# A change to a kernel

A Trainium2 kernel in raw Bass. Each change is traced through the code before it is run; then its result is given, and at the end why.

## The inputs

From the reference program:

~~~python
D_MODEL = 1024
BATCH = 1
SEQ = 256
DEPTH = 1
GRID_W = 64
CTX_LEN = 256
HG_HEADS = 4
HG_DK = 128
HG_DV = 128
GLA_HEADS = 4
GLA_DK = 64
GLA_DV = 128
GLA_GATE_RANK = 16
GLA_GATE_NORM = 16.0
HG_KW = HG_HEADS * HG_DK
HG_VW = HG_HEADS * HG_DV
GLA_KW = GLA_HEADS * GLA_DK
GLA_VW = GLA_HEADS * GLA_DV
D_MIX = HG_VW + GLA_VW
CHUNK = 64
PEER_HEADS = 8
PEER_NKEYS = 128
PEER_EXPERTS = PEER_NKEYS * PEER_NKEYS
PEER_DQ = 256
PEER_TOPK = 16
PEER_BLOCK = 128
ALPHA = (2.0 * DEPTH) ** 0.25
BETA = (8.0 * DEPTH) ** -0.25
EPS = 1e-6
LB_FLOOR = 1e-30
IN_SPLITS = (HG_KW, HG_KW, HG_KW, HG_VW, HG_VW, GLA_KW, GLA_KW, GLA_VW, GLA_VW, GLA_GATE_RANK, GLA_GATE_RANK)
D_IN = sum(IN_SPLITS)
IN_SPLIT_POINTS = [int(p) for p in np.cumsum(IN_SPLITS)[:-1]]
DEPTH_2 = 2
Q_BLOCK = 128
D_MIX_2 = D_MODEL
LRU_WIDTH = D_MIX_2 // 2
LRU_BLOCKS = 8
LRU_BLOCK_W = LRU_WIDTH // LRU_BLOCKS
CONV_W = 4
RG_C = 8.0
ATTN_WIDTH = D_MIX_2 - LRU_WIDTH
DIFF_HEADS = 4
DIFF_DH = DIFF_VDIM // 2
def setup_inputs(seed=0):
    out = dict(first_inputs(seed))
    for name, value in second_inputs(seed + 1).items():
        if name != "x":
            out[name + "_2"] = value
    return out
def setup_inputs(seed=0):
    import zlib
    import numpy as np
    out = dict(_drawn_inputs(seed))
    spreads = {}
    factors = {'ctx': 3.005,
     'c_ctx': 3.117,
     'b_ada': 3.127,
     'b_gk': 8.0,
     'hg_norm': 8.0,
     'gla_norm': 8.0,
     'ln1_g_2': 3.965,
     'ln2_g_2': 2.983,
     'gate_a_b_2': 8.0,
     'gate_x_b_2': 8.0,
     'lam_q1_2': 8.0,
     'lam_k1_2': 4.793,
     'lam_k2_2': 3.232,
     'subln_g_2': 8.0,
     'final_g_2': 2.889}
    for name, (base, spread) in spreads.items():
        noise = np.random.default_rng([zlib.crc32(name.encode()), seed]).standard_normal(out[name].shape)
        drawn = base * np.exp(spread * noise) if base else spread * noise
        out[name] = __import__('jax').numpy.asarray(drawn.astype(out[name].dtype))
    for name, factor in factors.items():
        out[name] = (out[name] * factor).astype(out[name].dtype)
    return out
~~~

## The kernel

This version passes the check below. Parts that the changes do not touch are left out, as marked.

~~~python
import math
from contextlib import ExitStack
import numpy as np
import concourse.bass as bass
from concourse import mybir
F32 = mybir.dt.float32
F32R = mybir.dt.float32r
I32 = mybir.dt.int32
U32 = mybir.dt.uint32
BF16 = mybir.dt.bfloat16
ALU = mybir.AluOpType
ACT = mybir.ActivationFunctionType
# ... lines 13 to 15 left out
C = D // P
# ... lines 17 to 28 left out
HEADS = 8
# ... lines 30 to 40 left out
EXPERTS = 8
# ... lines 42 to 54 left out
    at, out = 0, {}
# ... lines 56 to 63 left out
        self.sem = sem
        self.base = 0
    def at(self, k):
        return self.base + k
# ... lines 68 to 76 left out
class Core:
    def __init__(self, nc, ctx):
# ... lines 79 to 83 left out
        self.slot = [ctx.enter_context(nc.sbuf_tensor(f"slot{u}", [P, C, P], F32)) for u in range(U)]
        self.landed = [self.count(f"tile_landed_{u}") for u in range(U)]
# ... lines 86 to 88 left out
    def sb(self, ctx, name, shape, dt=F32):
        return ctx.enter_context(self.nc.sbuf_tensor(name, shape, dt))
# ... lines 91 to 109 left out
    used, free = core.tiles_used, core.bank_free
# ... lines 111 to 113 left out
        def _(sp):
            if rounds > 1:
                with sp.Fori(1, rounds) as i:
                    for u in range(U):
                        sp.wait_ge(used.sem, used.at(1 - U) + i * U + u)
                        core.load_tile(sp, u, tiles(i * U + u))
            for u in range(U):
                sp.wait_ge(used.sem, used.at(T - U + u + 1))
                if next_tiles is not None:
                    core.load_tile(sp, u, next_tiles(u))
        @block.tensor
        def _(pe):
            with pe.Fori(0, rounds) as i:
                for u in range(U):
                    pe.wait_ge(core.landed[u].sem, core.landed[u].at(16) + i * 16)
                    pe.wait_ge(free.sem, free.at(u + 1) + i * U)
                    products(pe, i * U + u, u).then_inc(used.sem, 1)
        @block.vector
        def _(dve):
            with dve.Fori(0, rounds) as i:
                for u in range(U):
                    dve.wait_ge(used.sem, used.at(u + 1) + i * U)
                    evacuate(dve, i * U + u, u).then_inc(free.sem, 1)
# ... lines 137 to 145 left out
class Halver:
    def __init__(self, core, ctx, name, places=None):
        self.core = core
        if places is None:
            places = tuple(core.sb(ctx, f"{name}_tile_{part}", [P, 2, C, P], F32R) for part in ("high", "low"))
        self.tile_hi, self.tile_lo = places
        self.hi_ready, self.lo_ready, self.hi_used, self.moving_split, self.low_split = (
            core.count(n) for n in ("tile_high_ready", "tile_low_ready", "tile_high_used", "moving_high", "moving_low"))
    def credit(self, act):
        act.sem_inc(self.hi_used.sem, 2)
        act.sem_inc(self.lo_ready.sem, 2)
    def high(self, act, place, i):
        core, u = self.core, place % U
# ... lines 159 to 162 left out
    def lower(self, dve, place, i):
        core, slot = self.core, self.core.slot[place % U]
# ... lines 165 to 170 left out
        core, nc, skip = self.core, self.core.nc, not (opens and closes)
# ... lines 172 to 181 left out
    def reload(self, sp, place, i, tile):
        sp.wait_ge(self.lo_ready.sem, self.lo_ready.at(place - 1) + i * 4)
        self.core.load_tile(sp, place % U, tile)
    def split_high(self, act, split):
        for c in range(C):
            self.core.nc.scalar.activation(split.high[:, c, :], split.source[:, c, :], ACT.Copy).then_inc(self.moving_split.sem, 1)
# ... lines 188 to 199 left out
    used, free = core.tiles_used, core.bank_free
# ... lines 201 to 203 left out
    cut = lambda t: (lambda c: t[:, c, lo:lo + n])
    with core.nc.Block() as block:
        @block.sync
        def _(sp):
            if rounds > 1:
                with sp.Fori(1, rounds) as i:
                    for u in range(U):
                        halver.reload(sp, u, i, tiles(i * U + u))
            if next_tiles is not None:
                for u in range(U):
                    halver.reload(sp, T + u, 0, next_tiles(u))
        @block.scalar
        def _(act):
            halver.credit(act)
            if fresh:
                halver.split_high(act, split)
            with act.Fori(0, rounds) as i:
                for u in range(U):
                    halver.high(act, u, i)
        @block.tensor
        def _(pe):
            if fresh:
                pe.wait_ge(halver.low_split.sem, halver.low_split.at(C))
            with pe.Fori(0, rounds) as i:
                for u in range(U):
                    pe.wait_ge(free.sem, free.at(u + 1) + i * U)
                    halver.products(pe, u, i, lambda c: core.bank[u][:, 0:n], cut(split.high), cut(split.low), True, True)
# ... lines 231 to 270 left out
        def _(pe):
            if centre:
                for c in range(C):
                    last = nc.tensor.matmul(mean[:, 0:n], core.avg[:], x[:, c, 0:n], start=(c == 0), stop=(c == C - 1))
                last.then_inc(mean_ready.sem, 1)
            for c in range(C):
                pe.wait_ge(squared.sem, squared.at(c + 1))
                last = nc.tensor.matmul(var[:, 0:n], core.avg[:], sq[:, c, 0:n], start=(c == 0), stop=(c == C - 1))
            last.then_inc(var_ready.sem, 1)
        @block.vector
        def _(dve):
            steps = Steps(dve, own)
            if centre:
                dve.wait_ge(mean_ready.sem, mean_ready.at(1))
                for c in range(C):
                    nc.vector.tensor_tensor(xc[:, c, 0:n], x[:, c, 0:n], mean[:, 0:n], ALU.subtract)\
                        .then_inc(centred.sem, 1)
            dve.wait_ge(std_ready.sem, std_ready.at(1))
            if centre:
                dve.wait_ge(centred.sem, centred.at(C))
            steps.then(nc.vector.reciprocal(rstd[:, 0:n], std[:, 0:n]))
            for lo, hi, gain, shift in groups:
                for c in range(C):
                    nc.vector.scalar_tensor_tensor(out[:, c, lo:hi], src[:, c, lo:hi], gain[:, c:c + 1],
                                                   rstd[:, lo:hi], ALU.mult, ALU.mult).then_inc(scaled.sem, 1)
        @block.scalar
        def _(act):
            for c in range(C):
                if centre:
                    act.wait_ge(centred.sem, centred.at(c + 1))
                nc.scalar.activation(sq[:, c, 0:n], src[:, c, 0:n], ACT.Square).then_inc(squared.sem, 1)
            act.wait_ge(var_ready.sem, var_ready.at(1))
            nc.scalar.activation(std[:, 0:n], var[:, 0:n], ACT.Sqrt, bias=core.col("eps", 0)).then_inc(std_ready.sem, 1)
            k = 0
            for lo, hi, gain, shift in groups:
                for c in range(C):
                    k += 1
                    if shift is not None:
                        act.wait_ge(scaled.sem, scaled.at(k))
                        nc.scalar.activation(out[:, c, lo:hi], out[:, c, lo:hi], ACT.Identity, bias=shift[:, c:c + 1])\
                            .then_inc(shifted.sem, 1)
# ... lines 312 to 318 left out
    shifted.passed(sum(C for g in groups if g[3] is not None))
def kernel_program(nc, a):
    with ExitStack() as ctx:
        core = Core(nc, ctx)
        vec = core.sb(ctx, "vec", [P, NVEC])
        const = core.sb(ctx, "const", [P, 4, P])
        core.avg = core.sb(ctx, "avg", [P, P])
        core.avg_head = core.sb(ctx, "avg_head", [P, P])
        core.zeros = core.sb(ctx, "zeros", [P, P])
        core.vcols = lambda name: vec[:, COLS[name][0]:COLS[name][0] + COLS[name][1]]
        core.col = lambda name, j: vec[:, COLS[name][0] + j:COLS[name][0] + j + 1]
        core.ident = const[:, 0, :]
        core.rot = const[:, 1, :]
        core.iota = const[:, 2, :]
        core.before = const[:, 3, :]
        core.x1 = core.sb(ctx, "x1", [P, C, N])
        core.mod = core.sb(ctx, "mod", [P, 48, 2])
        core.mod2 = core.sb(ctx, "mod2", [P, DEPTH_2 * 48, 1])
        core.c2s = core.sb(ctx, "c2s", [P, C, 1])
        core.gain = core.sb(ctx, "gain", [P, DEPTH_2, 2, C])
        core.rate = core.sb(ctx, "lru_rate", [P, DEPTH_2, 2, 4])
        first_mixer(core, a, vec, const)
        retrieval(core, a)
        core.h = core.sb(ctx, "h", [P, C, N])
# ... lines 343 to 351 left out
def front(core, ctx, a, vec, const):
# ... lines 353 to 356 left out
    high, low, tile_hi, tile_lo = 0, 16, 32, 40
    Z, LA, ZT, K, Q, H, LAT, MASK, ACC, SMALL = 48, 72, 96, 114, 138, 144, 160, 168, 172, 176
    V = tile_hi
    def at(name, kb, shape, dt=F32):
        return nc.alloc_sbuf_tensor_at(name, shape, dt, offset=arena + int(kb * KB))
# ... lines 362 to 379 left out
    RING = 12
# ... lines 381 to 406 left out
    HALVED = 12
# ... lines 408 to 414 left out
    S = core.count
# ... lines 416 to 426 left out
    hi_ready, lo_ready, hi_used, used, emptied = (S(n) for n in (
# ... lines 428 to 454 left out
    flat = lambda t: t[:].rearrange("p t n -> p (t n)")
# ... lines 456 to 461 left out
    with nc.Block() as block:
        @block.sync
        def _(sp):
# ... lines 465 to 486 left out
            for n in range(SLOTS, T):
                if n < SLOTS + HALVED:
                    sp.wait_ge(lo_ready.sem, n - SLOTS + 1)
# ... lines 490 to 515 left out
        def _(act):
            def tile_high(n):
                u = n % SLOTS
                act.wait_ge(core.landed[u].sem, 16 * (n // SLOTS + 1))
                if n >= 2:
                    act.wait_ge(hi_used.sem, n - 1)
                    act.wait_ge(lo_ready.sem, n - 1)
                nc.scalar.activation(w_hi[:, n % 2], core.slot[u][:], ACT.Copy).then_inc(hi_ready.sem, 1)
# ... lines 524 to 608 left out
            for k in range(2):
                nc.scalar.activation(mod_rows[:, 0, 512 * k:512 * k + 512], core.bank[k][:, :], ACT.Copy).then_inc(rows_kept.sem, 1)
            act.wait_ge(ada_used.sem, 4)
            nc.scalar.activation(mod_rows[:, 1, 0:512], core.bank[2][:, :], ACT.Copy).then_inc(rows_kept.sem, 1)
# ... lines 613 to 648 left out
            nc.scalar.activation(as_grid(h_cols[:]), swap_grid(h[:, :, NC:L]), ACT.Copy).then_inc(turned.sem, 1)
# ... lines 650 to 681 left out
        def _(dve):
            def tile_low(n):
                if n >= 2:
                    dve.wait_ge(used.sem, n - 1)
                dve.wait_ge(hi_ready.sem, n + 1)
                nc.vector.tensor_tensor(w_lo[:, n % 2], core.slot[n % SLOTS][:], w_hi[:, n % 2].bitcast(F32), ALU.subtract).then_inc(lo_ready.sem, 1)
# ... lines 688 to 712 left out
            def log_sigmoid(g):
                dve.wait_ge(g_soft.sem, g + 1)
                zz, ll = (hg(z, g), hg(la, g)) if g < 2 else (gla(z), gla(la))
                nc.vector.scalar_tensor_tensor(ll, zz, 0.0, soft_t[g][:], ALU.min, ALU.subtract).then_inc(g_ls.sem, 1)
                dve.wait_ge(g_ls.sem, g + 1)
                if g < 2:
                    nc.vector.tensor_tensor(zz, ll, zz, ALU.subtract).then_inc(g_diff.sem, 1)
# ... lines 720 to 737 left out
            def gap(l):
# ... lines 739 to 742 left out
                nc.vector.tensor_tensor(blocks(flat(df), hh), blocks(bf, hh), mid, ALU.subtract).then_inc(gaps.sem, 1)
                mid = blocks(bb, hh)[:, :, hh:hh + 1].broadcast_to([P, 6 * N // (2 * hh), 2 * hh])
                nc.vector.tensor_tensor(blocks(flat(db), hh), blocks(bb, hh), mid, ALU.subtract).then_inc(gaps_b.sem, 1)
            def sides(l):
# ... lines 747 to 749 left out
                for out, src, f, side in ((ql, flat(q), df, 1), (ql, flat(q), db, 0), (kl, kf, df, 0), (kl, kb, db, 1)):
                    nc.vector.tensor_tensor(halves(flat(out), hh)[:, :, side, :], halves(src, hh)[:, :, side, :],
                                            halves(flat(f), hh)[:, :, side, :], ALU.mult).then_inc(sided.sem, 1)
# ... lines 753 to 801 left out
            nc.vector.tensor_tensor(lb_gap, log_1mlb, log_lb, ALU.subtract).then_inc(bound.sem, 1)
# ... lines 803 to 806 left out
            for c in range(C):
                nc.vector.tensor_tensor(x[:, c, :], x[:, c, :], core.bank[4][:, :], ALU.subtract).then_inc(centred.sem, 1)
# ... lines 809 to 827 left out
            for c in range(C + 1):
# ... lines 829 to 832 left out
                if c > 0:
                    dve.wait_ge(h_high.sem, 2 * c)
                    dve.wait_ge(h_made.sem, 2 * c)
                    nc.vector.tensor_tensor(h_lo[:, c - 1, :], h[:, c - 1, :], h_hi[:, c - 1, :].bitcast(F32), ALU.subtract).then_inc(h_low.sem, 1)
# ... lines 837 to 876 left out
            nc.vector.tensor_tensor(flat(kl), kf, kb, ALU.add).then_inc(sided.sem, 1)
# ... lines 878 to 921 left out
        def _(pe):
# ... lines 923 to 945 left out
            def tile(n):
                out = tile_bank(n)[:, :]
                pe.wait_ge(hi_ready.sem, n + 1)
# ... lines 949 to 952 left out
                last.then_inc(hi_used.sem, 1)
                pe.wait_ge(lo_ready.sem, n + 1)
# ... lines 955 to 957 left out
            def first_pair():
                pe.wait_ge(hi_ready.sem, 2)
                pe.wait_ge(lo_ready.sem, 1)
                for c in range(C):
                    pe.wait_ge(h_low.sem, c + 1)
                    for n in range(2):
                        nc.tensor.matmul(core.bank[n][:, :], w_hi[:, n, c, :], h_hi[:, c, :], start=(c == 0), stop=False)
                        last = nc.tensor.matmul(core.bank[n][:, :], w_hi[:, n, c, :], h_lo[:, c, :], start=False, stop=False)
                        if c == C - 1:
                            last.then_inc(hi_used.sem, 1)
# ... lines 968 to 971 left out
                pe.wait_ge(lo_ready.sem, 2)
# ... lines 973 to 975 left out
            def whole_tile(n):
                u, w, bank = n % SLOTS, TILES[n], tile_bank(n)
                pe.wait_ge(core.landed[u].sem, 16 * (n // SLOTS + 1))
# ... lines 979 to 1135 left out
class CentredParts:
    def __init__(self, core, ctx_sb, name, x, out, gain, shift, banks):
        self.core, self.x, self.out, self.gain, self.shift = core, x, out, gain, shift
# ... lines 1139 to 1152 left out
    def vector(self, dve):
        nc = self.core.nc
        dve.wait_ge(self.mean_ready.sem, self.mean_ready.at(1))
        for c in range(C):
            nc.vector.tensor_tensor(self.xc[:, c, :], self.x[:, c, :], self.mean, ALU.subtract).then_inc(self.centred.sem, 1)
# ... lines 1158 to 1178 left out
def mixer_to_query(core, a, mix, h, within, halver, split, qt, keys):
# ... lines 1180 to 1190 left out
    loaded, late_loaded, doubled, used, added = core.count("residual_loaded"), core.count("late_out_loaded"), core.count("residual_scaled"), core.tiles_used, core.count("residual_gated")
# ... lines 1192 to 1200 left out
    with nc.Block() as block:
        @block.sync
        def _(sp):
            sp.dma_start(xl[:], a["x"][:, :, NC:L]).then_inc(loaded.sem, 16)
            sp.dma_start(keys[:], a["keys"]).then_inc(keys_loaded.sem, 16)
            for t in range(U, C):
                sp.dma_start(tile[t][:].rearrange("p c m -> p (c m)"), a["w_out"][t]).then_inc(late_loaded.sem, 16)
            for u in range(U):
                sp.wait_ge(used.sem, out_used(u + 1))
                core.load_tile(sp, u, a["w_query"][u])
            with sp.Fori(1, rounds) as i:
                for u in range(U):
                    halver.reload(sp, u, i, a["w_query"][i * U + u])
            for u in range(U):
                halver.reload(sp, T + u, 0, a["peer_u"][u])
        @block.tensor
        def _(pe):
# ... lines 1218 to 1220 left out
            def project_two():
                for u in range(2):
                    pe.wait_ge(free.sem, free.at(u + 1))
                    pe.wait_ge(halver.hi_ready.sem, halver.hi_ready.at(u + 1))
                    pe.wait_ge(halver.lo_ready.sem, halver.lo_ready.at(u + 3))
                for c in range(C):
                    pe.wait_ge(halver.low_split.sem, halver.low_split.at(c + 1))
                    for u in range(2):
                        out = core.bank[u][:, 0:N]
                        nc.tensor.matmul(out, halver.tile_hi[:, u, c, :], split.high[:, c, :], start=(c == 0), stop=False)
                        high = nc.tensor.matmul(out, halver.tile_hi[:, u, c, :], split.low[:, c, :], start=False, stop=False)
                        low = nc.tensor.matmul(out, halver.tile_lo[:, u, c, :], split.high[:, c, :], start=False, stop=(c == C - 1))
                        if c == C - 1:
                            high.then_inc(halver.hi_used.sem, 1)
# ... lines 1235 to 1238 left out
            for t in range(C):
                if t < U:
                    pe.wait_ge(core.landed[t].sem, core.landed[t].at(0))
# ... lines 1242 to 1265 left out
        def _(act):
            act.wait_ge(loaded.sem, loaded.at(16))
            for t in range(C):
                nc.scalar.activation(xl[:, t, :], xl[:, t, :], ACT.Copy, scale=ALPHA).then_inc(doubled.sem, 1)
            halver.credit(act)
# ... lines 1271 to 1288 left out
        def _(dve):
# ... lines 1290 to 1292 left out
            def low(c):
                dve.wait_ge(two.shifted.sem, two.shifted.at(c + 1))
                nc.vector.tensor_tensor(split.low[:, c, :], h[:, c, :], split.high[:, c, :].bitcast(F32), ALU.subtract).then_inc(halver.low_split.sem, 1)
# ... lines 1296 to 1306 left out
            for c in range(C):
                nc.vector.tensor_tensor(two.xc[:, c, :], core.x1[:, c, :], two.mean, ALU.subtract).then_inc(two.centred.sem, 1)
# ... lines 1309 to 1333 left out
    for u in range(U):
        core.landed[u].passed(16 * rounds)
# ... lines 1336 to 1374 left out
def early_bank(core, n):
    return core.bank[4 + n % 4][:, 0:N]
def choose(core, a, split, qt, keys, picked, stage, early, within):
    nc = core.nc
    ordinals = within(114, "ordinals", [P, TOPK, TOPK * HEADS], BF16)
    halver = Halver(core, None, "early", tuple(within(kb, f"early_tile_{part}", [P, 2, C, P], F32R) for kb, part in ((0, "high"), (8, "low"))))
    places = iter([33, 73])
    at, names = 0, {}
    sets = []
    for tt in range(2):
        at = next(places)
        names = {}
        for name, shape, dt in (("s", [P, 16, P], F32), ("s_rest", [P, 16, P], F32), ("v", [P, HEADS, 2, TOPK], F32), ("vi", [P, HEADS, 2, TOPK], U32),
                                ("vif", [P, 2, TOPK, HEADS], BF16), ("cand", [P, HEADS, 10, 8], F32), ("cand_rest", [P, HEADS, 10, 8], F32),
                                ("top", [P, HEADS, TOPK], F32), ("pos", [P, HEADS, TOPK], U32), ("rc", [P, 2, HEADS, TOPK], U32),
                                ("rcf", [P, 2, TOPK * HEADS], F32), ("last_row", [P, TOPK * HEADS], F32), ("abf", [P, 2, TOPK * HEADS], BF16),
                                ("hit", [P, TOPK, TOPK, HEADS], BF16), ("out", [P, 3, HEADS, TOPK], F32), ("tot", [P, HEADS], F32)):
            names[name] = within(at, f"{name}_{tt}", shape, dt)
            at += max(0.25, math.prod(shape[1:]) * (2 if dt is BF16 else 4) / 1024)
        sets.append(names)
    loaded, scored, own, expd, ready, turned, kept, scores_kept = (
        core.count(x) for x in ("keys_loaded", "keys_scored", "choose_vector_steps", "choice_exp", "choice_ready",
                                "choice_turned", "choice_kept", "scores_kept"))
# ... lines 1398 to 1406 stand in the diff
    with nc.Block() as block:
        @block.sync
        def _(sp):
            def store(n):
# ... lines 1411 to 1418 stand in the diff
                store(n)
        @block.tensor
        def _(pe):
            def scores(tt):
                for g in range(4):
                    for j in range(4):
                        t = 4 * g + j
                        last = nc.tensor.matmul(core.bank[4 * (1 - tt) + g][:, j * P:j * P + P], qt[:, t, tt * P:tt * P + P], keys[:, t % 2, :],
                                                start=True, stop=True)
                    last.then_inc(scored.sem, 1)
            def dot(n):
                if n < 4:
# ... lines 1431 to 1438 stand in the diff
                    last = nc.tensor.matmul(early_bank(core, n), slot(n)[:, c, :], split.source[:, c, :], start=(c == 0), stop=(c == C - 1))
                last.then_inc(used.sem, 1)
            def split_dot(k, out):
                pe.wait_ge(halver.hi_ready.sem, halver.hi_ready.at(k + 1))
                for c in range(C):
                    nc.tensor.matmul(out, halver.tile_hi[:, k % 2, c, :], split.high[:, c, :], start=(c == 0), stop=False)
                    last = nc.tensor.matmul(out, halver.tile_hi[:, k % 2, c, :], split.low[:, c, :], start=False, stop=False)
                last.then_inc(halver.hi_used.sem, 1)
                pe.wait_ge(halver.lo_ready.sem, halver.lo_ready.at(k + 3))
                for c in range(C):
                    last = nc.tensor.matmul(out, halver.tile_lo[:, k % 2, c, :], split.high[:, c, :], start=False, stop=(c == C - 1))
                last.then_inc(used.sem, 1)
# ... lines 1451 to 1454 left out
                for j in range(3):
                    last = nc.tensor.transpose(core.bank[tt][:, j * P:j * P + P], sets[tt]["out"][:, j, :, :].rearrange("p h k -> p (h k)"), core.ident)
                last.then_inc(turned.sem, 1)
            pe.wait_ge(loaded.sem, loaded.at(16))
            scores(0)
            scores(1)
            for n in range(TE):
                dot(n)
                if n == TURN_AFTER:
                    turn(0)
            turn(1)
# ... lines 1466 to 1489 stand in the diff
                nc.vector.tensor_tensor(cand[:, :, 2:9, :], v[:, :, 0, 1:8].rearrange("p h (k o) -> p h k o", o=1).broadcast_to([P, HEADS, 7, 8]),
# ... lines 1491 to 1497 stand in the diff
                steps.then(nc.vector.tensor_copy(rcf[:].rearrange("p w (k h) -> p w k h", h=HEADS), rc[:].rearrange("p w h k -> p w k h")))
                row, place = rcf[:, 0, :], rcf[:, 1, :]
                nc.vector.scalar_tensor_tensor(last_row[:], row, 9.0, place, ALU.is_equal, ALU.mult)
                nc.vector.tensor_scalar(abf[:, 0, :], row, 1.0, 0.0, ALU.subtract, ALU.max)
                steps.then(nc.vector.tensor_scalar(abf[:, 1, :], row, 1.0, 8.0, ALU.is_equal, ALU.mult))
# ... lines 1503 to 1508 stand in the diff
                    steps.then(nc.vector.tensor_tensor(hit[:], hit[:], vif[:, w].rearrange("p n (o h) -> p n o h", o=1).broadcast_to([P, TOPK, TOPK, HEADS]),
                                                       ALU.mult))
# ... lines 1511 to 1522 stand in the diff
                dve.wait_ge(turned.sem, turned.at(tt + 1))
                nc.vector.tensor_copy(picked[:, :, tt * P:tt * P + P], core.bank[tt][:, 0:3 * P].rearrange("p (j n) -> p j n", n=P))\
                    .then_inc(kept.sem, 1)
# ... lines 1526 to 1567 stand in the diff
        count.passed(k)
    for u in range(U):
        core.landed[u].passed(16 * (TE // U))
    for k in range(STAGES):
        stored[k].passed(16 * len(range(k, TE, STAGES)))
n_own = []
def spread_weights(core, ctx, a, h, picked, picked_room, weights, stage, early):
    nc = core.nc
    B = 4
    W = 4
    G = 16
# ... lines 1579 to 1585 left out
    used, geled = core.tiles_used, core.count("early_gelu")
# ... lines 1587 to 1592 left out
    with nc.Block() as block:
        @block.sync
        def _(sp):
            def store(i, r):
                sp.wait_ge(geled.sem, geled.at(r + 1) + i * STAGES)
                sp.dma_start(early[:, bass.ds(i * (STAGES * N) + (EARLY_IN_CHOICE + r) * N, N)], stage[:, r, :]).then_inc(stored[r].sem, 16)
            with sp.Fori(0, R - 1) as i:
                for r in range(STAGES):
                    sp.wait_ge(used.sem, used.at(r + 1) + i * STAGES)
                    core.load_tile(sp, r, a["peer_u"][i * STAGES + (EARLY_IN_CHOICE + STAGES + r)])
                    store(i, r)
            for r in range(STAGES):
                sp.wait_ge(used.sem, used.at(EARLY_IN_SPREAD - STAGES + r + 1))
                core.load_tile(sp, r, a["peer_v"][r])
                store(R - 1, r)
        @block.vector
        def _(dve):
            dve.sem_inc(made.sem, W)
            nc.vector.tensor_scalar(minus, picked[:, 2, :], -1.0, None, ALU.mult).then_inc(negated.sem, 1)
            with dve.Fori(0, R) as i:
                for k in range(G):
                    w, t0 = k % W, i * (G * B) + k * B
                    dve.wait_ge(made.sem, made.at(k + 1) + i * G)
                    nc.vector.tensor_tensor(one_a[:, w], iota_b, first_keys(t0), ALU.is_equal).then_inc(marked.sem, 1)
                    for j in range(B - 1):
                        nc.vector.tensor_scalar(one_b[:, w, j, :], core.iota, picked[:, 1, bass.ds(t0 + j, 1)],
                                                picked[:, 2, bass.ds(t0 + j, 1)], ALU.is_equal, ALU.mult).then_inc(marked.sem, 1)
        @block.scalar
        def _(act):
# ... lines 1622 to 1642 left out
            for q in range(G * R):
# ... lines 1644 to 1649 left out
                nc.scalar.activation(weights[:, q * B:q * B + B, :], core.bank[k % W][:, :].rearrange("p (b n) -> p b n", n=P), ACT.Copy)\
# ... lines 1651 to 1654 left out
        def _(pe):
            def dot_part(i, m):
                r, c = m // C, m % C
                if c == 0:
                    pe.wait_ge(core.landed[r].sem, core.landed[r].at(16) + i * 16)
                    pe.wait_ge(geled.sem, geled.at(r + 1 - STAGES) + i * STAGES)
                last = nc.tensor.matmul(core.bank[4 + r][:, 0:N], core.slot[r][:, c, :], h[:, c, :], start=(c == 0), stop=(c == C - 1))
# ... lines 1662 to 1678 left out
    for r in range(STAGES):
        core.landed[r].passed(16 * R)
# ... lines 1681 to 1688 left out
def experts(core, ctx, a, weights, split, side, early):
# ... lines 1690 to 1696 left out
    used = core.tiles_used
    geled, weighed, weigh_steps, act_high = (core.count(n) for n in ("expert_gelu", "expert_weighed", "weigh_steps", "act_high_made"))
    halver = Halver(core, ctx, "expert")
# ... lines 1700 to 1702 left out
    S = DEPTH_2 * 6
# ... lines 1704 to 1714 left out
    with nc.Block() as block:
# ... lines 1716 to 1759 left out
        def _(pe):
            def dot(place, i, w):
                halver.products(pe, place, i, lambda c: core.bank[w][:, 0:N], lambda c: split.high[:, c, :], lambda c: split.low[:, c, :], True, True)
            def add(place, i, w, stop=False):
                v_hi, v_lo = (t[:, place % 2].rearrange("p (b c) m -> p b (c m)", b=2) for t in (halver.tile_hi, halver.tile_lo))
                tokens = lambda t, tt: t[:, w, tt * P:tt * P + P]
                pe.wait_ge(halver.hi_ready.sem, halver.hi_ready.at(place + 1) + i * 4)
# ... lines 1767 to 1771 left out
                last.then_inc(halver.hi_used.sem, 1)
                pe.wait_ge(halver.lo_ready.sem, halver.lo_ready.at(place + 3) + i * 4)
# ... lines 1774 to 1831 left out
        def _(act):
# ... lines 1833 to 1835 left out
            def act_to_high(w, n, i=0):
                act.wait_ge(weigh_steps.sem, weigh_steps.at(n + 1) + i)
                nc.scalar.activation(act_hi[:, w, :], act_g[:, w, :], ACT.Copy).then_inc(act_high.sem, 1)
# ... lines 1839 to 1890 left out
        def _(dve):
# ... lines 1892 to 1897 left out
            def act_to_low(w, n, i=0):
                dve.wait_ge(act_high.sem, act_high.at(n + 1) + i)
                nc.vector.tensor_tensor(act_lo[:, w, :], act_g[:, w, :], act_hi[:, w, :].bitcast(F32), ALU.subtract).then_inc(weighed.sem, 1)
# ... lines 1901 to 2022 left out
class NormParts:
    def __init__(self, core, ctx, name, x, out, gain, shift, bank, room, halver=None, split=None, splits=0):
        self.core, self.x, self.out, self.gain, self.shift, self.var = core, x, out, gain, shift, bank[:, 0:N]
        self.halver, self.split, self.splits = halver, split, splits
# ... lines 2027 to 2048 left out
    def low(self, dve, c):
        nc, split, halver = self.core.nc, self.split, self.halver
        dve.wait_ge(self.scaled.sem, self.scaled.at(c + 1))
        dve.wait_ge(halver.moving_split.sem, halver.moving_split.at(self.splits + c + 1))
        nc.vector.scalar_tensor_tensor(split.low[:, c, :], self.out[:, c, :], self.shift[:, c:c + 1], split.high[:, c, :].bitcast(F32),
                                       ALU.add, ALU.subtract).then_inc(halver.low_split.sem, 1)
# ... lines 2055 to 2059 left out
    def scalar(self, act, between=None):
# ... lines 2061 to 2081 left out
        self.core, self.x, self.first, self.gate, self.products = core, x, first, gate, products
# ... lines 2083 to 2094 left out
class FromExperts:
    def __init__(self, core, x, first, room):
        self.core, self.x, self.first = core, x, first
# ... lines 2098 to 2107 left out
        core, nc = self.core, self.core.nc
# ... lines 2109 to 2126 left out
    def vector(self, dve):
        core, nc, x = self.core, self.core.nc, self.x
# ... lines 2129 to 2136 left out
        for c in range(C):
            nc.vector.tensor_tensor(x[:, c, :], x[:, c, :], core.bank[4][:, 0:N], ALU.subtract).then_inc(self.centred.sem, 1)
# ... lines 2139 to 2155 left out
        core, nc = self.core, self.core.nc
# ... lines 2157 to 2163 left out
    def scalar(self, act):
        core, nc, x = self.core, self.core.nc, self.x
        for half in range(2):
            out, bank = self.part(0, half)
            nc.scalar.activation(out, bank, ACT.Copy).then_inc(self.kept_0.sem, 1)
# ... lines 2169 to 2187 left out
class Positions:
    def __init__(self, core, ctx, a, cos, sin, hide, lam, room):
        self.core, self.a, self.cos, self.sin, self.hide, self.lam = core, a, cos, sin, hide, lam
# ... lines 2191 to 2196 left out
    def sync(self, sp):
        a, sem = self.a, self.loaded.sem
        sp.dma_start(self.row[:], a["pos"].rearrange("(o n) -> o n", o=1).broadcast_to([P, N])).then_inc(sem, 16)
# ... lines 2200 to 2217 left out
        for tt in range(2):
# ... lines 2219 to 2245 left out
def mix_layer(core, ctx, a, l, x, mods, cos, sin, hide, lam, next_tiles, router, split, halver):
# ... lines 2247 to 2270 left out
    pos = Positions(core, ctx, a, cos, sin, hide, lam, s[:, 8:16, :]) if l == 0 else None
# ... lines 2272 to 2274 left out
    HALVED = EARLY_SPLIT + MIDDLE_SPLIT + [n for n in range(T) if 4 <= ORDER[n] < 8]
    K = len(HALVED)
    RING = [k for k in range(K) if HALVED[k] not in (2, 3)]
# ... lines 2278 to 2280 left out
    tile_hi = lambda k: halver.tile_hi[:, RING.index(k) % 2] if k in RING else spare[HALVED[k] - 2][:]
    tile_lo = lambda k: halver.tile_lo[:, RING.index(k) % 2] if k in RING else spare[HALVED[k]][:]
# ... lines 2283 to 2290 left out
    used = core.tiles_used
# ... lines 2292 to 2295 left out
    with nc.Block() as block:
# ... lines 2297 to 2316 left out
        def _(pe):
            def pair():
                for c in range(C):
                    pe.wait_ge(halver.low_split.sem, halver.low_split.at(C + c + 1))
                    for u in range(2):
# ... lines 2322 to 2325 left out
                        if c == C - 1:
                            high.then_inc(halver.hi_used.sem, 1)
# ... lines 2328 to 2339 left out
            def tile(n):
# ... lines 2341 to 2346 left out
                pe.wait_ge(core.landed[u].sem, core.landed[u].at(16 * (n // U + 1)))
# ... lines 2348 to 2458 left out
            if ahead:
                for u in range(2):
                    pe.wait_ge(halver.hi_ready.sem, halver.hi_ready.at(u + 1))
                    pe.wait_ge(halver.lo_ready.sem, halver.lo_ready.at(u + 3))
# ... lines 2463 to 2470 left out
        def _(act):
            def tile_high(k):
                n = HALVED[k]
                u = n % U
                act.wait_ge(core.landed[u].sem, core.landed[u].at(16 * (n // U + 1)))
                if previous(k) is not None:
                    act.wait_ge(high_used.sem, high_used.at(previous(k) + 1))
                    act.wait_ge(low_made.sem, low_made.at(previous(k) + 1))
                nc.scalar.activation(tile_hi(k), core.slot[u][:], ACT.Copy).then_inc(high_made.sem, 1)
            def next_high(u):
                act.wait_ge(used.sem, used.at(T))
                act.wait_ge(core.landed[u].sem, core.landed[u].at(16 * (T // U + 1)))
                nc.scalar.activation(halver.tile_hi[:, u], core.slot[u][:], ACT.Copy).then_inc(halver.hi_ready.sem, 1)
            def activations_high(first_chunk, last_chunk):
                for c in range(first_chunk, last_chunk):
                    nc.scalar.activation(split.high[:, c, :], h[:, c, :], ACT.Copy).then_inc(halver.moving_split.sem, 1)
# ... lines 2487 to 2549 left out
            for g in range(H):
                act.wait_ge(flipped.sem, flipped.at(g + 1))
                nc.scalar.activation(pt[:, g], core.bank[g][:, :].rearrange("p (k n) -> p k n", n=N), ACT.Copy).then_inc(flip_kept.sem, 1)
# ... lines 2553 to 2568 left out
        def _(dve):
            flat = lambda t: t[:].rearrange("p t n -> p (t n)")
            both = lambda t: t[:].rearrange("p (o n) -> p o n", o=1).broadcast_to([P, 2, N])
            def tile_low(k):
                dve.wait_ge(high_made.sem, high_made.at(k + 1))
                if previous(k) is not None:
                    dve.wait_ge(used.sem, used.at(HALVED[previous(k)] + 1))
                nc.vector.tensor_tensor(tile_lo(k), core.slot[HALVED[k] % U][:], tile_hi(k).bitcast(F32), ALU.subtract).then_inc(low_made.sem, 1)
# ... lines 2577 to 2614 left out
            def finish(g):
                dve.wait_ge(expd.sem, expd.at(4 * g + 4))
                four, rest = tot[:, 4 * g:4 * g + 4], tot[:, 4 * g + 2:4 * g + 4]
                nc.vector.reciprocal(four, four).then_inc(finished.sem, 1)
                dve.wait_ge(finished.sem, finished.at(4 * g + 1))
                nc.vector.tensor_scalar(rest, rest, lam[:, l], None, ALU.mult).then_inc(finished.sem, 1)
# ... lines 2621 to 2624 left out
                for tt in range(2):
                    j = 4 * g + tt
                    dve.wait_ge(finished.sem, finished.at(4 * g + 3 + tt))
                    nc.vector.scalar_tensor_tensor(s[:, j, :], s[:, j, :], tot[:, j:j + 1], s[:, j + 2, :], ALU.mult, ALU.subtract).then_inc(mixed.sem, 1)
# ... lines 2629 to 2652 left out
            nc.vector.tensor_tensor(flat(i_), flat(i_), flat(conv), ALU.mult).then_inc(lru_in.sem, 1)
# ... lines 2654 to 2659 left out
            nc.vector.scalar_tensor_tensor(flat(r), flat(a2), 1.0, flat(th), ALU.add, ALU.mult).then_inc(lru_ready.sem, 1)
# ... lines 2661 to 2668 left out
            nc.vector.tensor_tensor(flat(i_), flat(i_), flat(r), ALU.mult).then_inc(lru_in.sem, 1)
# ... lines 2670 to 2681 left out
            nc.vector.tensor_tensor(mix[:, 0:T4, :].rearrange("p t n -> p (t n)"), flat(conv), flat(gy), ALU.mult).then_inc(lru_mixed.sem, 1)
# ... lines 2683 to 2716 left out
def feed_forward(core, ctx, gu, down, next_tiles, split, halver):
# ... lines 2718 to 2722 left out
    used, free = core.tiles_used, core.pair_free
# ... lines 2724 to 2726 left out
    with nc.Block() as block:
        @block.sync
        def _(sp):
            with sp.Fori(1, R1) as i:
                for u in range(U):
                    halver.reload(sp, u, i, gu[u % 2, i * 2 + u // 2])
            with sp.Fori(0, R2) as i:
                for u in range(U):
                    halver.reload(sp, U * R1 + u, i, down[i * U + u])
            for u in range(U):
                halver.reload(sp, U * R + u, 0, next_tiles(u))
        @block.tensor
        def _(pe):
            zero_banks(core, pe, range(4, 8))
            def gate_and_up(i, start):
                for u in range(start, U):
                    if u % 2 == 0:
                        pe.wait_ge(free.sem, free.at(u // 2 + 1) + i * 2)
                    halver.products(pe, u, i, lambda c: core.bank[u][:, 0:N], lambda c: split.high[:, c, :], lambda c: split.low[:, c, :],
                                    True, True)
            gate_and_up(0, 2)
            with pe.Fori(1, R1) as i:
                gate_and_up(i, 0)
            with pe.Fori(0, R2) as i:
                for u in range(U):
                    pe.wait_ge(ready.sem, ready.at(u + 1) + i * U)
                    part = lambda t: t[:, bass.ds(i * U + u, 1), :].rearrange("p o n -> p (o n)")
                    halver.products(pe, U * R1 + u, i, lambda m: core.bank[4 + m // 2][:, (m % 2) * N:(m % 2) * N + N],
                                    lambda m: part(hid_hi), lambda m: part(hid_lo), False, False)
        @block.scalar
        def _(act):
            def silu(w, i):
                act.wait_ge(used.sem, used.at(2 * w + 1) + i * U)
                nc.scalar.activation(sg[:, w, :], core.bank[2 * w][:, 0:N], ACT.Silu).then_inc(silued.sem, 1)
            def round_(place, i, before, here, start=0):
                for u in range(start, U):
                    halver.high(act, place + u, i)
                    if u == 1 and before is not None:
                        silu(1, before)
                    if u == 3 and here:
                        silu(0, i)
            round_(0, 0, None, True, 2)
            with act.Fori(1, R1) as i:
                round_(0, i, i - 1, True)
            round_(U * R1, 0, R1 - 1, False)
            with act.Fori(1, R2) as i:
                round_(U * R1, i, None, False)
        @block.vector
        def _(dve):
            def hidden(w, i):
# ... lines 2777 to 2783 left out
                nc.vector.tensor_tensor(lo, whole[:, w, :], hi.bitcast(F32), ALU.subtract).then_inc(ready.sem, 1)
# ... lines 2785 to 2805 left out
def routed_feed_forward(core, ctx, a, x, gate):
# ... lines 2807 to 2810 left out
    lg, top, idx, idf = sb("logits", [P, 2, EXPERTS]), sb("route_top", [P, 2, 8]), sb("route_idx", [P, 2, 8], U32), sb("route_idf", [P, 2, 8])
# ... lines 2812 to 2846 left out
    hi_ready, lo_ready, used = core.count("wide_high_ready"), core.count("wide_low_ready"), core.count("wide_used")
# ... lines 2848 to 3227 left out
        at, n = COLS[name]
# ... lines 3229 to 3256 left out
    at = np.cumsum([0, 512, 512, 512, 512, 512, 256, 256, 512, 512, 16, 16])
# ... lines 3258 to 3297 left out
~~~

## The check

Each version is built for the chip and then run in the instruction-level simulator with its race detector on. The run must end, and the outputs must be finite and agree with the reference within bounds. A version can fail by a data race, a semaphore race, a deadlock, NaN or inf, wrong values, a read of memory that it has not written, or a refusal by the build. The simulator fills memory that was never written with NaN and refuses most reads of bytes that still belong to an earlier tile.

## Change 1, to the kernel above

~~~diff
--- before.py
+++ after.py
@@ -1398,9 +1398,9 @@
     used, geled = core.tiles_used, core.count("early_gelu")
     stored = [core.count(f"early_stored_{k}") for k in range(STAGES)]
     TE = EARLY_IN_CHOICE
-    EXP_AFTER = (12, 26)
-    TURN_AFTER = 16
-    K = (TE + 1) // 2
+    EXP_AFTER = (11, 25)
+    TURN_AFTER = 15
+    K = TE // 4
     slot = lambda n: core.slot[n % U]
     def landed(engine, n):
         engine.wait_ge(core.landed[n % U].sem, core.landed[n % U].at(16 * (n // U + 1)))
@@ -1411,8 +1411,8 @@
                 sp.wait_ge(geled.sem, geled.at(n + 1))
                 sp.dma_start(early[:, n * N:n * N + N], stage[:, n % STAGES, :]).then_inc(stored[n % STAGES].sem, 16)
             for n in range(TE):
-                if n % 2 == 0:
-                    sp.wait_ge(halver.lo_ready.sem, halver.lo_ready.at(n // 2 + 3))
+                if n % 4 == 0:
+                    sp.wait_ge(halver.lo_ready.sem, halver.lo_ready.at(n // 4 + 3))
                 else:
                     sp.wait_ge(used.sem, used.at(n + 1))
                 core.load_tile(sp, n % U, a["peer_u"][n + 4] if n + 4 < TE + 3 else a["peer_v"][3])
@@ -1431,8 +1431,8 @@
                     pe.wait_ge(scores_kept.sem, scores_kept.at(n + 1))
                 else:
                     pe.wait_ge(geled.sem, geled.at(n - 3))
-                if n % 2 == 0:
-                    split_dot(n // 2, early_bank(core, n))
+                if n % 4 == 0:
+                    split_dot(n // 4, early_bank(core, n))
                     return
                 landed(pe, n)
                 for c in range(C):
@@ -1466,24 +1466,37 @@
         @block.vector
         def _(dve):
             steps = Steps(dve, own)
+            def tile_low(k):
+                if k >= 2:
+                    dve.wait_ge(used.sem, used.at(4 * k - 7))
+                dve.wait_ge(halver.hi_ready.sem, halver.hi_ready.at(k + 1))
+                nc.vector.tensor_tensor(halver.tile_lo[:, k % 2], slot(4 * k)[:], halver.tile_hi[:, k % 2].bitcast(F32), ALU.subtract)\
+                    .then_inc(halver.lo_ready.sem, 1)
             def pick(tt, s, s_rest, v, vi, vif, cand, cand_rest, top, pos, rc, rcf, last_row, abf, hit, out, tot):
-                def best(vals, rest, n, outs, idxs):
+                def best(vals, rest, n, outs, idxs, low_first=None, low_second=None):
                     for j in range(n):
                         if n == 16 and j % 4 == 0:
                             dve.wait_ge(scores_kept.sem, scores_kept.at(4 * tt + j // 4 + 1))
                         ins = nc.vector.max(outs(j)[:, 0:8], vals(j))
                     steps.then(ins)
+                    if low_first is not None:
+                        tile_low(low_first)
                     for j in range(n):
                         nc.vector.max_index(idxs(j)[:, 0:8], outs(j)[:, 0:8], vals(j))
                         ins = nc.vector.match_replace(rest(j), outs(j)[:, 0:8], vals(j), NEG)
                     steps.then(ins)
+                    if low_second is not None:
+                        tile_low(low_second)
                     for j in range(n):
                         ins = nc.vector.max(outs(j)[:, 8:16], rest(j))
                     steps.then(ins)
                     for j in range(n):
                         ins = nc.vector.max_index(idxs(j)[:, 8:16], outs(j)[:, 8:16], rest(j))
                     steps.then(ins)
-                best(lambda j: s[:, j, :], lambda j: s_rest[:, j, :], 16, lambda j: v[:, j // 2, j % 2, :], lambda j: vi[:, j // 2, j % 2, :])
+                best(lambda j: s[:, j, :], lambda j: s_rest[:, j, :], 16, lambda j: v[:, j // 2, j % 2, :], lambda j: vi[:, j // 2, j % 2, :],
+                     None, (1, 5)[tt])
+                if tt == 1:
+                    tile_low(6)
                 nc.vector.tensor_copy(vif[:], vi[:].rearrange("p h w n -> p w n h"))
                 nc.vector.tensor_tensor(cand[:, :, 0:2, :].rearrange("p h r c -> p h (r c)"), v[:, :, 0, 0:1].broadcast_to([P, HEADS, TOPK]),
                                         v[:, :, 1, :], ALU.add)
@@ -1491,7 +1504,7 @@
                                         v[:, :, 1:2, 0:8].broadcast_to([P, HEADS, 7, 8]), ALU.add)
                 steps.then(nc.vector.tensor_tensor(cand[:, :, 9, :], v[:, :, 0, 8:16], v[:, :, 1, 0:1].broadcast_to([P, HEADS, 8]), ALU.add))
                 flat = lambda t: (lambda j: t[:, j].rearrange("p a b -> p (a b)"))
-                best(flat(cand), flat(cand_rest), HEADS, lambda j: top[:, j, :], lambda j: pos[:, j, :])
+                best(flat(cand), flat(cand_rest), HEADS, lambda j: top[:, j, :], lambda j: pos[:, j, :], 2 if tt == 0 else None)
                 nc.vector.tensor_scalar(rc[:, 0], pos[:], 3, None, ALU.logical_shift_right)
                 steps.then(nc.vector.tensor_scalar(rc[:, 1], pos[:], 7, None, ALU.bitwise_and))
                 nc.vector.tensor_tensor(out[:, 2], top[:], top[:, :, 0:1].broadcast_to([P, HEADS, TOPK]), ALU.subtract).then_inc(ready.sem, 1)
@@ -1503,6 +1516,8 @@
                 nc.vector.tensor_tensor(abf[:, 0, :], abf[:, 0, :], last_row[:], ALU.add)
                 steps.then(nc.vector.tensor_tensor(abf[:, 1, :], abf[:, 1, :], place, ALU.add))
                 steps.then(nc.vector.tensor_tensor(abf[:, 1, :], abf[:, 1, :], last_row[:], ALU.subtract))
+                if tt == 0:
+                    tile_low(3)
                 for w in range(2):
                     steps.then(nc.vector.tensor_tensor(hit[:].rearrange("p n k h -> p n (k h)"), abf[:, w:w + 1, :].broadcast_to([P, TOPK, TOPK * HEADS]),
                                                        ordinals[:], ALU.is_equal))
@@ -1511,12 +1526,15 @@
                     for half in (8, 4, 2):
                         steps.then(nc.vector.tensor_tensor(hit[:, 0:half], hit[:, 0:half], hit[:, half:2 * half], ALU.add))
                     steps.then(nc.vector.tensor_tensor(out[:, w].rearrange("p h k -> p k h"), hit[:, 0], hit[:, 1], ALU.add))
+                if tt == 0:
+                    tile_low(4)
                 dve.wait_ge(expd.sem, expd.at(tt + 1))
                 steps.then(nc.vector.tensor_reduce(tot[:], out[:, 2], AX.X, ALU.add))
                 steps.then(nc.vector.reciprocal(tot[:], tot[:]))
                 nc.vector.tensor_tensor(out[:, 2], out[:, 2], tot[:].rearrange("p (h o) -> p h o", o=1).broadcast_to([P, HEADS, TOPK]), ALU.mult)\
                     .then_inc(ready.sem, 1)
             nc.vector.tensor_copy(ordinals[:], core.iota[:, 0:TOPK].rearrange("p (n o) -> p n o", o=1).broadcast_to([P, TOPK, TOPK * HEADS]))
+            tile_low(0)
             for tt in range(2):
                 pick(tt, **{name: t for name, t in sets[tt].items()})
             for tt in range(2):
@@ -1526,42 +1544,31 @@
             n_own.append(steps.k)
         @block.scalar
         def _(act):
+            def tile_high(k):
+                landed(act, 4 * k)
+                act.wait_ge(halver.hi_used.sem, halver.hi_used.at(k + 1))
+                act.wait_ge(halver.lo_ready.sem, halver.lo_ready.at(k + 1))
+                nc.scalar.activation(halver.tile_hi[:, k % 2], slot(4 * k)[:], ACT.Copy).then_inc(halver.hi_ready.sem, 1)
+            halver.credit(act)
+            tile_high(0)
             for tt in range(2):
                 for g in range(4):
                     act.wait_ge(scored.sem, scored.at(4 * tt + g + 1))
                     nc.scalar.activation(sets[tt]["s"][:, 4 * g:4 * g + 4, :], core.bank[4 * (1 - tt) + g][:, :].rearrange("p (j n) -> p j n", n=P), ACT.Copy)\
                         .then_inc(scores_kept.sem, 1)
-            def tile_high(k):
-                landed(act, 2 * k)
-                act.wait_ge(halver.hi_used.sem, halver.hi_used.at(k + 1))
-                act.wait_ge(halver.lo_ready.sem, halver.lo_ready.at(k + 1))
-                nc.scalar.activation(halver.tile_hi[:, k % 2], slot(2 * k)[:], ACT.Copy).then_inc(halver.hi_ready.sem, 1)
-            halver.credit(act)
-            tile_high(0)
-            tile_high(1)
             nc.scalar.activation(core.x1[:], core.x1[:], ACT.Copy, scale=ALPHA)
             for n in range(TE):
                 act.wait_ge(used.sem, used.at(n + 1))
                 if n >= STAGES:
                     act.wait_ge(stored[n % STAGES].sem, stored[n % STAGES].at(16 * (n // STAGES)))
                 nc.scalar.activation(stage[:, n % STAGES, :], early_bank(core, n), ACT.Gelu_apprx_tanh).then_inc(geled.sem, 1)
-                if n % 2 == 0 and n + 4 < TE:
-                    tile_high(n // 2 + 2)
+                if n % 4 == 0 and n + 4 < TE:
+                    tile_high(n // 4 + 1)
                 if n in EXP_AFTER:
                     tt = EXP_AFTER.index(n)
                     act.wait_ge(ready.sem, ready.at(2 * tt + 1))
                     out = sets[tt]["out"]
                     nc.scalar.activation(out[:, 2], out[:, 2], ACT.Exp).then_inc(expd.sem, 1)
-        @block.gpsimd
-        def _(pool):
-            for k in range(K):
-                if k >= 2:
-                    pool.wait_ge(used.sem, used.at(2 * k - 3))
-                pool.wait_ge(halver.hi_ready.sem, halver.hi_ready.at(k + 1))
-                for c in range(0, C, 2):
-                    last = nc.gpsimd.tensor_tensor(halver.tile_lo[:, k % 2, c:c + 2, :], slot(2 * k)[:, c:c + 2, :],
-                                                   halver.tile_hi[:, k % 2, c:c + 2, :].bitcast(F32), ALU.subtract)
-                last.then_inc(halver.lo_ready.sem, 1)
     loaded.passed(16)
     halver.passed(K, False)
     for count, k in ((scored, 8), (own, n_own.pop()), (scores_kept, 8), (expd, 2), (ready, 4), (turned, 2), (kept, 2), (used, TE), (geled, TE)):
~~~

### Trace

1. The hunks, in the diff's order.
- Constants: `EXP_AFTER` to (11, 25), `TURN_AFTER` to 15, `K = TE // 4`.
- Sync: every fourth reload waits on `lo_ready` instead of every second; the others wait on `used`.
- PE: `split_dot(n // 4, ...)` for `n % 4 == 0`; the other tiles use the plain product from `slot(n)`.
- Vector: new `tile_low(k)`, writing `halver.tile_lo[:, k % 2]` and incrementing `lo_ready`. It is placed for k = 0 before the picks, 1, 2, 3, 4 in pick 0, and 5, 6 in pick 1.
- Scalar: `tile_high` now takes slot `4 * k`; `credit` and `tile_high(0)` move ahead of the score copies; `tile_high(1)` moves into the loop.
- GpSimd: the block that made the low halves is removed.

2. Counts. The literal for `EARLY_IN_CHOICE` is left out. `core.landed[u].passed(16 * (TE // U))` gives every slot the same count, and the last load puts `peer_v[3]` in slot (TE-1) % 4. The spread then uses slots 0, 1, 2 for tiles TE and up. So TE is a multiple of 4 (U = 4). The passing code reached n = 26 in `EXP_AFTER`, so TE is at least 28. Seven `tile_low` calls (0 to 6) fit TE = 28, where K = 7: split tiles n = 0, 4, ..., 24, and highs 0 plus n = 0, 4, ..., 20 giving k = 1 to 6. Would TE = 32 break it? Yes: `split_dot(7)` would wait on a low that nobody makes. The new `K` and the hand-placed seven agree with 28, but the printed lines do not fix it. The rest uses 28.

3. First trips. `act` adds 2 to `hi_used` and 2 to `lo_ready`. `tile_high(0)` waits for slot 0 landed, then at(1) on both, which the credits meet. `hi_ready` becomes 1. DVE `tile_low(0)` has no `used` wait, waits at(1) and raises `lo_ready` to 3. The score copies follow on ACT. PE runs both score passes without needing any of this. `dot(0)` waits `scores_kept` 1, `hi_ready` 1 and `lo_ready.at(3)`: met. Sync at n = 0 waits `lo_ready.at(3)`, then overwrites slot 0 with tile 4. Readers of tile 0 in slot 0 are `tile_high(0)` and `tile_low(0)` only, since `split_dot` reads the halves. Both are finished at 3, the first through `hi_ready`.

4. Is the next pair live? ACT finishes gelu 0, then `tile_high(1)` waits for the second landing in slot 0 (32), and at(2) on the credits. DVE in pick 0 meets `tile_low(1)` after `max_index`/`match_replace`. That first `best` needs `scores_kept` 1 to 4, which ACT issues before its gelu loop. PE `dot(4)` needs `geled` 1, `hi_ready` 2 and `lo_ready.at(4)`: met by low 1. Tiles 1, 2 and 3 are plain products and wait only on landings and `scores_kept`.

5. Middle trips, followed for a cycle between DVE, ACT and PE.
- Low 2: `used.at(1)`, `hi_ready` 3. High 2 follows gelu 4, which needs `dot(4)`, which needs low 1, already past.
- `ready` 1 is issued after the second `best`, thus after low 2 and before low 3.
- Low 3: `used.at(5)`, `hi_ready` 4. High 3 follows gelu 8; `dot(8)` needs low 2. Tile 12 is loaded by sync at n = 8 after `lo_ready.at(5)`, low 2's increment.
- ACT at n = 11 waits `ready` 1, issued before low 3: no cycle.
- Low 4: `used.at(9)`, `hi_ready` 5. High 4 follows gelu 12, whose `dot(12)` needs low 3, past. Exp at n = 11 precedes it and is already fed.
- DVE then waits `expd` 1, given at n = 11. `ready` 2 follows.

6. `turn(0)` comes after `dot(15)`. Its opening lines are left out; a wait for the finished pick is expected there. Does pick 0 need anything PE does after n = 15? Its last demand is `hi_ready` 5, from ACT after gelu 12. PE has already issued `dot(12)`. With the old 16, `dot(16)` needs low 4, which also comes first. The move to 15 is harmless.

7. Last trips.
- Low 5 sits inside pick 1's first `best`: `used.at(13)`, `hi_ready` 6 from high 5 after gelu 16. `dot(16)` needs low 4, past.
- Low 6: `used.at(17)`, `hi_ready` 7 from high 6 after gelu 20. `dot(20)` needs low 5, past. Tile 24's load at sync n = 20 waits `lo_ready.at(8)`, which is 2 + 6 lows (0 to 5): met.
- `dot(24)` needs `lo_ready.at(9)` = 2 + 7: met. ACT at n = 25 waits `ready` 3, issued after low 6, without any need of exp 2. DVE then waits `expd` 2 and receives it.
- Sync n = 24 waits at(9), the final value. Each store waits `geled(n+1)`, which ACT issues before the next high it would block. No cycle exists.

8. Buffer reuse. High k overwrites `tile_hi[k % 2]`: it waits `hi_used.at(k+1)`, that is 2 credits plus splits 0 to k-2, and `lo_ready.at(k+1)`, lows 0 to k-2. Both readers of the older half are covered. Low k overwrites `tile_lo[k % 2]`: its reader is `split_dot(k-2)`, tile 4k-8, whose completion makes `used` 4k-7, the exact wait. PE attaches the increment to the last matmul; the Trainium skill's TensorE page states that matmuls complete in program order.

9. Could a semaphore race arise? `lo_ready` is raised by ACT's credit, then by DVE. DVE's first increment follows `hi_ready` 1, after the credit on ACT's in-order queue. `hi_used` from PE also follows `hi_ready`. So every threshold has one meaning. The removed Pool block had increments of `lo_ready` only, now wholly replaced; 7 lows match `halver.passed(K, False)` with K = 7.

10. Operand legality of `tile_low`: shapes [P, C, P] in all three, two SBUF inputs from partition 0, F32R output with the high bitcast to F32. The Trainium skill's VectorE page warns about two SBUF inputs starting in different quadrants; here both start in quadrant 0. Each insertion sits after a `steps.then`, apart from low 0, which follows the `ordinals` copy; it touches other bytes, and many steps separate `ordinals` from its read.

11. The earlier `tile_high(0)` is the one real reordering: it formerly followed `scores_kept` 8, hence all reads of `qt` and `keys`. Does kb 0 to 16 overlap them? Their placement is left out. `qt` holds 16 x 256 x 4 B = 16 KB and `keys` 1 KB; the choose layout uses 0 to 16 and then 33 onward, leaving exactly 17 KB at 16 to 33. That fits them without overlap, though it is inferred. `split.source`, now read for n = 2 as well, was already read for odd n.

12. PSUM: `early_bank` n uses banks 4 to 7, guarded by `scores_kept(n+1)` for n < 4 and `geled(n-3)` after; unchanged by which product runs. Values: plain fp32 products replace split ones, no less exact in intent.

13. Weighing. No fault follows from the printed lines. The riskiest new access is sync's reload of slot 0 over a tile DVE still subtracts, closed by `halver.lo_ready.at(n // 4 + 3)`. What remains open is the unseen value of TE and the unseen place of `qt` and `keys`; both fit the arithmetic. The forecast is a pass.

Verdict before the run: it passes the check (chance of passing: 87 in 100).

### Result

The version passed the check. It also gave the right result on a Trainium2 chip.

## Why change 1 passed

A near version deadlocked:

~~~text
DeadlockException: Deadlock detected!
simulate(): machine quiescent with 17 timeline(s) still parked — deadlock:
  core 0 I-3198: parked on SemWait { wait: SyncWait { sync_type: semaphore, id: 192, ant_name: Some("growth_ready"), wait_mode: sem_ge_imm, wait_value: Some(9), wait_reg: None }, receive_overhead_ns: 0 }
  core 0 I-3423: parked on SemWait { wait: SyncWait { sync_type: semaphore, id: 192, ant_name: Some("growth_ready"), wait_mode: sem_ge_imm, wait_value: Some(9), wait_reg: None }, receive_overhead_ns: 12 }
[cut]
~~~

From that version to this one (the hunks that bear on the fault; 10 others are left out):

~~~diff
--- before.py
+++ after.py
@@ -1540,11 +1546,10 @@
         def _(act):
             def tile_high(k):
-                landed(act, 3 * k)
+                landed(act, 4 * k)
                 act.wait_ge(halver.hi_used.sem, halver.hi_used.at(k + 1))
                 act.wait_ge(halver.lo_ready.sem, halver.lo_ready.at(k + 1))
-                nc.scalar.activation(halver.tile_hi[:, k % 2], slot(3 * k)[:], ACT.Copy).then_inc(halver.hi_ready.sem, 1)
+                nc.scalar.activation(halver.tile_hi[:, k % 2], slot(4 * k)[:], ACT.Copy).then_inc(halver.hi_ready.sem, 1)
             halver.credit(act)
             tile_high(0)
-            tile_high(1)
             for tt in range(2):
                 for g in range(4):
@@ -1558,6 +1563,6 @@
                     act.wait_ge(stored[n % STAGES].sem, stored[n % STAGES].at(16 * (n // STAGES)))
                 nc.scalar.activation(stage[:, n % STAGES, :], early_bank(core, n), ACT.Gelu_apprx_tanh).then_inc(geled.sem, 1)
-                if n % 3 == 0 and n + 6 < TE:
-                    tile_high(n // 3 + 2)
+                if n % 4 == 0 and n + 4 < TE:
+                    tile_high(n // 4 + 1)
                 if n in EXP_AFTER:
                     tt = EXP_AFTER.index(n)
~~~

The easiest place to break is ACT's wait inside `tile_high`, between two gelus. After gelu n it runs `tile_high(n // 4 + 1)`, which is tile n + 4. Sync loads that tile in its own trip n, before that trip's `store(n)`, and after `store(n - 1)`, which waits only for `geled.at(n)`. ACT has already given that increment. Trip n's own wait, `halver.lo_ready.at(n // 4 + 3)`, is one that `dot(n)` passed before gelu n, so the landing always comes.

The near version ran `tile_high(n // 3 + 2)` after gelu n, which is tile n + 6. Sync loads that one in trip n + 2, after `store(n + 1)`, which waits for `geled.at(n + 2)`. At n = 0, ACT waits for tile 6 in slot 2 before issuing gelu 1. Sync stops in `store(1)` at `geled.at(2)` and never reaches the load of tile 6. PE stops in `dot(5)`, which also needs `geled.at(2)`.

The message prints two waits on one semaphore with one value, I-3198 and I-3423 at 9. These are likely those two waiters, on a semaphore that kept the earlier name `growth_ready`; the message does not say so, and the rest is cut. The deciding rule comes from the code: the in-order ACT and sync streams must not each wait for a later item of the other.

The trace in hindsight. The forecast was right. The deciding point is the end of step 7, "Each store waits `geled(n+1)`, which ACT issues before the next high it would block". It is true, but one line covers it. Steps 3, 5 and 7 place the loads of tiles 4, 12 and 24 in trips 0, 8 and 20, but none sets a load against the store ahead of it: tile n + 4 in trip n, behind `store(n - 1)`. Step 4 names the second landing in slot 0, whose load step 3 had placed.

Step 2 rests on the left-out `EARLY_IN_CHOICE`, step 6 on the left-out opening of `turn`, and step 11 on the unprinted places of `qt` and `keys`. The pass settles those doubts for this run: no wait was left without a low, and no race or wrong value appeared. The chip result agrees.

To carry over. When a split or prefetch stride changes, compute for each wait on a landing which trip of the loading queue issues that load, and check that every wait ahead of it there is met without any later work of the waiting engine.
